# A change to a kernel

A Trainium2 kernel in raw Bass. Each change is traced through the code before it is run; then its result is given, and at the end why.

## The inputs

From the reference program:

~~~python
D_MODEL = 1024
BATCH = 1
SEQ = 1024
DEPTH = 1
A_W = D_MODEL // 2
CONV_A = 31
B_W = D_MODEL // 2
CONV_B = 3
C_HEADS = 8
C_HEAD_DIM = 64
C_W = C_HEADS * C_HEAD_DIM
Q_BLOCK = 128
M_HEADS = 4
M_HEAD_DIM = 64
M_W = M_HEADS * M_HEAD_DIM
MEM_LEN = 256
N_BRANCH = 4
ALPHA = (2.0 * DEPTH) ** 0.25
BETA = (8.0 * DEPTH) ** -0.25
LN_EPS = 1e-5
SPLITS = (
    2 * A_W, A_W,
    B_W, B_W, B_W, B_W,
    C_W, C_W, C_W, C_HEADS, C_W,
    M_W, M_W,
    N_BRANCH * D_MODEL,
)
IN_COLS = sum(SPLITS)
SPLIT_CUTS = tuple(int(c) for c in np.cumsum(SPLITS)[:-1])
kernel_name = 'hybrid_gated_conformer_shortconv_fox_memxattn'
_drawn_inputs = setup_inputs
def setup_inputs(seed: int = 0) -> dict:
    key = jax.random.key(seed)
    ks = jax.random.split(key, 20)
    f32 = jnp.float32
    nrm = lambda k, shape, scale: jax.random.normal(k, shape, f32) * scale
    return {
        'x': nrm(ks[0], (BATCH, SEQ, D_MODEL), 1.0),
        'mem': nrm(ks[1], (BATCH, MEM_LEN, D_MODEL), 1.0),
        'w_in': nrm(ks[2], (DEPTH, D_MODEL, IN_COLS), D_MODEL ** -0.5),
        'b_forget': jax.random.uniform(ks[3], (DEPTH, C_HEADS), f32, 1.0, 5.0),
        'conv_a_w': nrm(ks[4], (DEPTH, CONV_A, A_W), CONV_A ** -0.5),
        'conv_a_b': nrm(ks[5], (DEPTH, A_W), 0.02),
        'ln_a_g': 1.0 + nrm(ks[6], (DEPTH, A_W), 0.05),
        'ln_a_b': nrm(ks[7], (DEPTH, A_W), 0.02),
        'conv_b_w': nrm(ks[8], (DEPTH, CONV_B, B_W), CONV_B ** -0.5),
        'w_kv_mem': nrm(ks[9], (DEPTH, D_MODEL, 2 * M_W), D_MODEL ** -0.5),
        'mem_ln_g': 1.0 + nrm(ks[10], (D_MODEL,), 0.05),
        'mem_ln_b': nrm(ks[11], (D_MODEL,), 0.02),
        'p_a': nrm(ks[12], (DEPTH, A_W, D_MODEL), BETA * A_W ** -0.5),
        'p_b': nrm(ks[13], (DEPTH, B_W, D_MODEL), BETA * B_W ** -0.5),
        'p_c': nrm(ks[14], (DEPTH, C_W, D_MODEL), BETA * C_W ** -0.5),
        'p_m': nrm(ks[15], (DEPTH, M_W, D_MODEL), BETA * M_W ** -0.5),
        'w_out': nrm(ks[16], (DEPTH, D_MODEL, D_MODEL), BETA * D_MODEL ** -0.5),
        'ln_g': 1.0 + nrm(ks[17], (DEPTH, D_MODEL), 0.05),
        'ln_b': nrm(ks[18], (DEPTH, D_MODEL), 0.02),
    }
def setup_inputs(seed=0):
    import zlib
    import numpy as np
    out = dict(_drawn_inputs(seed))
    spreads = {}
    factors = {'mem': 5.878,
     'b_forget': 188.16,
     'conv_a_b': 64.0,
     'ln_a_g': 200.0,
     'ln_a_b': 200.0,
     'w_kv_mem': 5.636,
     'mem_ln_g': 8.0,
     'mem_ln_b': 22.44,
     'p_m': 5.514,
     'ln_b': 2.909,
     'conv_a_w': 2.865,
     'conv_b_w': 8.0,
     'p_b': 8.0,
     'p_c': 64.0}
    for name, (base, spread) in spreads.items():
        noise = np.random.default_rng([zlib.crc32(name.encode()), seed]).standard_normal(out[name].shape)
        drawn = base * np.exp(spread * noise) if base else spread * noise
        out[name] = __import__('jax').numpy.asarray(drawn.astype(out[name].dtype))
    for name, factor in factors.items():
        out[name] = (out[name] * factor).astype(out[name].dtype)
    return out
~~~

## The kernel

This version passes the check below. Parts that the changes do not touch are left out, as marked.

~~~python
from contextlib import ExitStack
import concourse.bass as bass
from concourse import mybir
F32 = mybir.dt.float32
F32R = mybir.dt.float32r
ACT = mybir.ActivationFunctionType
ALU = mybir.AluOpType
AX = mybir.AxisListType
P = 128
BIG = 1.0e30
def hybrid_mixer(nc, xT, x, mem, w_in, b_forget, conv_a_wT, conv_a_b, ln_a_g, ln_a_b, conv_b_wT,
                 w_kv_mem, mem_ln_g, mem_ln_b, p_a, p_b, p_c, p_m, w_out, ln_g, ln_b, out):
    D, T = xT.shape
    KT = D // P
    HALF = T // 2
    NT = T // P
    DT = D // P
    CONV_A, A_W = conv_a_wT.shape[1], conv_a_wT.shape[0]
    CONV_B, B_W = conv_b_wT.shape[1], conv_b_wT.shape[0]
    PAD_A, PAD_B = CONV_A - 1, CONV_B - 1
    HEADS = b_forget.shape[0]
    DH = 64
    C_W = HEADS * DH
    MEM = mem.shape[0]
    MT = MEM // P
    M_W = w_kv_mem.shape[1] // 2
    M_HEADS = M_W // DH
    CT = A_W // P
    MP = M_W // P
# ... lines 30 to 36 stand in the diff
                        ("m_q", M_W), ("m_gate", M_W), ("g", 4 * D)):
        col[name] = at
        at += width
    assert at == w_in.shape[1]
    S_C = 3
# ... lines 42 to 45 left out
    S_B = S_GM + 2 * DT
    S_GB = S_B + 4 * CT
    S_AG = S_GB + 2 * DT
    S_GA = S_AG + CT
    S_END = S_GA + 2 * DT
    BASE = (nc.sbuf_base + 63) // 64 * 64
    KB = 1024
    def at_(name, shape, dt, off):
        return nc.alloc_sbuf_tensor_at(name, shape, dt, offset=BASE + off)
    xT_hi = at_("xT_hi", [P, KT, T], F32R, 0)
    xT_lo = at_("xT_lo", [P, KT, T], F32R, 32 * KB)
# ... lines 57 to 59 left out
    z_hi = at_("z_hi", [P, CT, T], F32R, 104 * KB)
    z_lo = at_("z_lo", [P, CT, T], F32R, 88 * KB)
    z_raw = at_("z_raw", [P, CT, T], F32, 88 * KB)
# ... lines 63 to 74 left out
    q_stack = at_("q_stack", [P, 2, T], F32R, 120 * KB)
# ... lines 76 to 78 left out
    bias = at_("bias", [P, 2, T], F32, 152 * KB)
# ... lines 80 to 85 left out
    q_raw = at_("q_raw", [P, T], F32, 104 * KB)
    km_hi = at_("km_hi", [P, M_HEADS, MEM], F32R, 184 * KB)
    km_lo = at_("km_lo", [P, M_HEADS, MEM], F32R, 188 * KB)
    vm_stack = at_("vm_stack", [P, MT, M_HEADS, 2, DH], F32R, 192 * KB)
    xt = at_("xt", [P, T], F32, 196 * KB)
    sg = at_("sg", [P, T], F32, 200 * KB)
    q_stack1 = at_("q_stack1", [P, 2, T], F32R, 152 * KB)
    WA = PAD_A + T
    glu = at_("glu", [P, CT, WA], F32, 128 * KB)
    zm_raw = at_("zm_raw", [P, MP, T], F32, 144 * KB + 512)
    zm_lo = at_("zm_lo", [P, MP, T], F32R, 144 * KB + 512)
    zm_hi = at_("zm_hi", [P, MP, T], F32R, 152 * KB + 512)
    merged = at_("merged", [P, DT, T], F32, 164 * KB)
    ytmp = at_("ytmp", [P, 2, T], F32, 120 * KB)
# ... lines 100 to 110 stand in the diff
    y_tok = at_("y_tok", [P, 2, D], F32, 172 * KB)
    off = [204 * KB]
    def small(name, shape, dt=F32):
        n = 4
# ... lines 115 to 129 left out
    eps = small("eps", [P, 1])
# ... lines 131 to 143 left out
    with ctx:
        pj = ctx.enter_context(nc.psum_tensor("pj", [P, 4, HALF], F32))
        pt = ctx.enter_context(nc.psum_tensor("pt", [P, 2, HALF], F32))
        po = ctx.enter_context(nc.psum_tensor("po", [P, 2, HALF], F32))
        def sem(name):
            return ctx.enter_context(nc.semaphore(name))
# ... lines 150 to 155 left out
        s_cst = sem("constants_made")
# ... lines 157 to 162 left out
        s_pj = sem("half_accumulated")
        s_pjfree = sem("half_evacuated")
# ... lines 165 to 199 left out
        s_ca = sem("conv_steps")
        s_cb = sem("convb_steps")
        s_bt = sem("b_times_conv")
        s_yt = sem("gated_y_made")
        s_add = sem("branch_added")
# ... lines 205 to 210 stand in the diff
        s_an = sem("a_scaled")
        s_ag = sem("a_affine")
        s_at = sem("a_tanh")
        s_as = sem("a_silu_made")
        s_wo = [sem(f"wout_loaded{k}") for k in range(KT)]
        s_woh = sem("wout_hi_made")
        s_wol = sem("wout_lo_made")
        s_gh = sem("merged_hi_made")
        s_gl = sem("merged_lo_made")
        s_lnp = sem("ln_params_loaded")
        s_xtk = [sem(f"x_tok_loaded{i}") for i in range(2)]
        s_out_pj = sem("out_half_accumulated")
        s_yk = sem("residual_added")
# ... lines 224 to 233 left out
        STK_PAIR = 2 * STK_HEAD
        UNIT_STEPS = CONV_A + 1
        CONV_STEPS = 1 + 2 * CT * UNIT_STEPS
# ... lines 237 to 245 left out
        def batches(i):
            first, last = 1 - i % 2, 2 * (i // 2) + 1
# ... lines 248 to 266 left out
        def _(sp):
# ... lines 268 to 342 left out
            sp.wait_ge(s_zlo, 3 * CT + MP)
            for k in range(KT):
                sp.dma_start(wout_raw[:, k, :], w_out[k * P:(k + 1) * P, :]).then_inc(s_wo[k], 16)
# ... lines 346 to 348 left out
            sp.wait_ge(s_gl, DT)
# ... lines 350 to 361 left out
        def _(pe):
            def k_steps(s, j, h, k0, k1, bank, nk=KT, r_hi=xT_hi, r_lo=xT_lo):
                t = slice(h * HALF, (h + 1) * HALF)
                for k in range(k0, k1):
                    for e, piece in enumerate(pieces(nk)):
                        if h == 0 and k == piece.start:
                            pe.wait_ge(s_wlo, 2 * s + 1 + e)
                    nc.tensor.matmul(pj[:, bank, :], w_hi[:, j % 2, k, :], r_hi[:, k, t], start=k == 0, stop=False)
                    nc.tensor.matmul(pj[:, bank, :], w_hi[:, j % 2, k, :], r_lo[:, k, t], start=False, stop=False)
                    mm = nc.tensor.matmul(pj[:, bank, :], w_lo[:, j % 2, k, :], r_hi[:, k, t],
# ... lines 372 to 379 stand in the diff
                        pe.wait_ge(s_pjfree, 2 * s)
                    k_steps(s, j, h, 0, nk, 2 * (j % 2) + h, nk, r_hi, r_lo)
            def stream_part(s, j, n0, n1):
                for n in range(n0, n1):
                    d, h, k = n // (2 * KT), n // KT % 2, n % KT
                    if k == 0:
                        pe.wait_ge(s_pjfree, 2 * (s + d) + h - 1)
                    k_steps(s + d, j + d, h, k, k + 1, h)
            pe.wait_ge(s_wfs, 2)
            for k in range(KT):
                pe.wait_ge(s_xlo, k + 1)
                for h in range(2):
                    for r in (xT_hi, xT_lo):
                        mm = nc.tensor.matmul(po[:, h, :], wf_stack[:, k, :], r[:, k, h * HALF:(h + 1) * HALF],
                                              start=k == 0 and r is xT_hi, stop=k == KT - 1 and r is xT_lo)
                    if k == KT - 1:
                        mm.then_inc(s_f, 1)
# ... lines 397 to 399 left out
            def scores(c, u):
# ... lines 401 to 407 left out
                for k0, k1 in parts:
                    nc.tensor.matmul(scores_ps[:, k0:k1], q_stack[:, a, i * P:(i + 1) * P],
                                     k_stack_hi[:, a, k0:k1], start=True, stop=False)
                    mm = nc.tensor.matmul(scores_ps[:, k0:k1], q_stack[:, a, i * P:(i + 1) * P],
                                          k_stack_lo[:, a, k0:k1], start=False, stop=True)
                mm.then_inc(s_s, 1)
            def turn(c, u):
# ... lines 415 to 417 left out
                for n, slots in enumerate(batches(i)):
                    x_ = tb_before(u) + n
                    pe.wait_ge(s_tlo, TB_PAIR * c + x_ - 1)
                    for q, slot in enumerate(slots):
                        kt = top - slot
                        mm = nc.tensor.transpose(pt[:, x_ % 2, q * P:(q + 1) * P],
                                                 probs[:, u % 2, kt * P:(kt + 1) * P], ident[:, :])
                    mm.then_inc(s_tb, 1)
            def weigh(c, n):
# ... lines 427 to 431 left out
                for slot in range(top + 1):
                    for r in (pT_hi, pT_lo):
                        mm = nc.tensor.matmul(po[:, n % 2, 0:2 * P],
# ... lines 435 to 437 left out
                mm.then_inc(s_pv, 1)
            CUTS = [(2, 2)] * 15 + [(1, 1)]
            def pair(c, last):
                s = 4 * c
                pe.wait_ge(s_pjfree, 8 * c + 6)
                for b in range(2):
                    for k in range(4):
                        mm = nc.tensor.transpose(pt[:, b, k * P:(k + 1) * P],
                                                 v_raw[:, (4 * b + k) * P:(4 * b + k + 1) * P], ident[:, :])
                    mm.then_inc(s_tb, 1)
                for u in range(UNITS):
# ... lines 449 to 451 left out
                    stream_part(s + S_C, S_C, 4 * u + cut, 4 * u + cut2)
                    if u + 2 < UNITS or not last:
                        scores(c, u + 2)
                    stream_part(s + S_C, S_C, 4 * u + cut2, 4 * u + 4)
# ... lines 456 to 461 stand in the diff
                pe.wait_ge(s_mn, m + 1)
                for kb in range(KT // 4):
                    if n >= 2:
                        pe.wait_ge(s_mte, n - 1)
                    for k in range(4):
                        mm = nc.tensor.transpose(pt[:, n % 2, k * P:(k + 1) * P],
# ... lines 468 to 474 stand in the diff
            for c in range(MP):
                for k in range(KT):
                    mm = nc.tensor.matmul(po[:, c, 0:MEM], wkv[:, k, c * P:(c + 1) * P], memT[:, k, :],
                                          start=k == 0, stop=k == KT - 1)
                mm.then_inc(s_kv, 1)
            for m in range(MT):
                for k in range(KT):
                    mm = nc.tensor.matmul(pt[:, m, 0:M_W], memT[:, k, m * P:(m + 1) * P], wkv[:, k, M_W:2 * M_W],
                                          start=k == 0, stop=k == KT - 1)
                mm.then_inc(s_kv, 1)
            stream_tile(2, 2)
            scores(0, 0)
            scores(0, 1)
            pe.wait_ge(s_kvl, 2 * MP + MT)
            pe.wait_ge(s_pjfree, 2 * S_C)
# ... lines 490 to 493 left out
            def mscores(w):
# ... lines 495 to 499 left out
                for a in range(2):
# ... lines 501 to 503 left out
                    mm = nc.tensor.matmul(o, q, km_lo[:, 2 * m + a, :], start=False, stop=True)
                mm.then_inc(s_s, 1)
            def mweigh(g):
                pe.wait_ge(s_tlo, TB + 2 * g + 2)
                for a in range(2):
                    pe.wait_ge(s_oadd, PV + 2 * g + a - 1)
                    for t in range(MT):
                        for r in (pT_hi, pT_lo):
                            mm = nc.tensor.matmul(
# ... lines 513 to 515 left out
                    mm.then_inc(s_pv, 1)
# ... lines 517 to 519 left out
            for w in range(2 * NT):
# ... lines 521 to 524 left out
                for q in range(2 * MT):
                    mm = nc.tensor.transpose(pt[:, w % 2, q * P:(q + 1) * P],
                                             probs[:, w % 2, q * P:(q + 1) * P], ident[:, :])
                mm.then_inc(s_tb, 1)
# ... lines 529 to 533 left out
            mweigh(NT - 1)
            for j in range(2):
                stream_tile(S_GC - 2 + j, j, back=0)
            def merge(s0, nk, r_hi, r_lo, z_count):
                with pe.Fori(0, DT) as dt:
# ... lines 539 to 562 stand in the diff
                    stream_tile(S_B + 4 * ct + j, j)
            merge(S_GB, CT, z_hi, z_lo, CT + MP + CT)
            with pe.Fori(0, CT // 2) as i:
# ... lines 566 to 589 stand in the diff
                if part.start == 0:
                    act.wait_ge(s_wld[j % 2], raw_count(sh, j))
                    if free:
                        act.wait_ge(s_pj, 4 * sh + 2 * j - 2)
                for k in pieces(nk)[part]:
                    nc.scalar.activation(w_hi[:, j % 2, k, :], w_raw[:, j % 2, k, :], ACT.Copy).then_inc(s_whi, 1)
            def evac_half(s, bank, h, func, scale):
                act.wait_ge(s_pj, 2 * s + h + 1)
                if h == 0:
                    act.wait_ge(s_pjfree, 2 * s)
                nc.scalar.activation(xt[:, h * HALF:(h + 1) * HALF], pj[:, bank, :], func, scale=scale).then_inc(s_xt, 1)
            def evac(s, j, func, scale):
# ... lines 602 to 605 left out
            nc.scalar.activation(wf_stack[:, :, 0:HEADS], wf_raw[:, :, :], ACT.Copy).then_inc(s_fa, 1)
            for k in range(KT):
                act.wait_ge(s_x[k], 16)
                nc.scalar.activation(xT_hi[:, k, :], x_raw[:, k, :], ACT.Copy).then_inc(s_xhi, 1)
# ... lines 610 to 612 left out
            act.wait_ge(s_ms, MT)
            act.wait_ge(s_fix, 1)
            nc.scalar.activation(rstd[:, 0:MT], mv[:, :, 1], ACT.Sqrt, bias=eps[:, 0:1]).then_inc(s_mr, 1)
            for h in range(2):
                act.wait_ge(s_f, h + 1)
                nc.scalar.activation(f_l[:, h * HALF:(h + 1) * HALF], po[32:32 + HEADS, h, :],
                                     ACT.Copy).then_inc(s_fa, 1)
# ... lines 620 to 637 left out
            def raw_half(s, h, dst, scale):
                act.wait_ge(s_pj, 2 * s + h + 1)
                nc.scalar.activation(dst[:, h * HALF:(h + 1) * HALF], pj[:, h, :], ACT.Copy,
                                     scale=scale).then_inc(s_pjfree, 1)
# ... lines 642 to 654 left out
            def exp(c, u):
                i = u % NT
                act.wait_ge(s_sp, UNITS * c + u + 1)
                nc.scalar.activation(probs[:, u % 2, 0:(i + 1) * P], probs[:, u % 2, 0:(i + 1) * P], ACT.Exp,
                                     scale=-1.0, bias=rmin[:, u % 2, 1:2],
# ... lines 660 to 724 left out
            def mexp(w):
# ... lines 726 to 728 left out
                for a in range(2):
                    op = nc.scalar.activation(probs[:, w % 2, a * MEM:(a + 1) * MEM],
                                              pj[:, 2 + w % 2, a * MEM:(a + 1) * MEM], ACT.Exp,
                                              bias=rmin[:, w % 2, a:a + 1], accum_out=rsum[:, w % 2, a:a + 1])
# ... lines 733 to 764 left out
            for ct in range(CT):
                if ct == 0:
                    act.wait_ge(s_zpre, CT + MP)
                nc.scalar.activation(z_hi[:, ct, :], z_raw[:, ct, :], ACT.Copy).then_inc(s_zhi, 1)
            evac(S_GC - 2, 0, ACT.Tanh, 0.5)
            for m in range(MP):
                nc.scalar.activation(zm_hi[:, m, :], zm_raw[:, m, :], ACT.Copy).then_inc(s_zhi, 1)
            split_w(S_GC // 2, 0)
            def merge_step(s0, dt, nk, last=False):
# ... lines 774 to 779 left out
                if not last:
                    split_w(sh, 2, part=slice(1, 2))
            with act.Fori(0, DT) as dt:
                merge_step(S_GC, dt, CT)
            with act.Fori(0, DT) as dt:
                merge_step(S_GM, dt, MP)
            def b_step(ct, squares=False):
                s = S_B + 4 * ct
                sh = S_B // 2 + 2 * ct
                split_w(sh, 1)
                evac(s, 0, ACT.Copy, 1.0)
                split_w(sh, 2)
                if squares:
# ... lines 793 to 813 stand in the diff
                act.wait_ge(s_an, ct + 1)
                nc.scalar.activation(glu[:, ct, PAD_A:WA], glu[:, ct, PAD_A:WA], ACT.Identity,
                                     scale=lag[:, ct:ct + 1], bias=lab[:, ct:ct + 1]).then_inc(s_ag, 1)
            for ct in range(CT):
# ... lines 818 to 820 left out
                nc.scalar.activation(an_rstd[:, :], glu[:, ct, PAD_A:WA], ACT.Tanh, scale=0.5).then_inc(s_at, 1)
            with act.Fori(2, DT) as dt:
                merge_step(S_GB, dt, CT)
            act.wait_ge(s_as, CT)
            with act.Fori(0, CT // 2) as i:
                sh = S_AG // 2 + i
                for j in range(2):
                    split_w(sh, j + 1)
                    evac(S_AG + 2 * i + j, j, ACT.Tanh, 0.5)
                    act.wait_ge(s_zpre, 2 * CT + MP + 2 * i + j + 1)
                    nc.scalar.activation(z_hi[:, bass.ds(2 * i + j, 1), :].rearrange("p o t -> p (o t)"), sg[:, :],
                                         ACT.Copy).then_inc(s_zhi, 1)
            with act.Fori(0, DT - 1) as dt:
                merge_step(S_GA, dt, CT)
# ... lines 835 to 845 stand in the diff
                                     bias=eps[:, 0:1]).then_inc(s_osd, 1)
        @block.gpsimd
        def _(pool):
            def split_w(s, j, nk=KT):
                for e, k in enumerate(pieces(nk)):
                    pool.wait_ge(s_whi, 2 * s + e + 1)
                    nc.gpsimd.tensor_tensor(w_lo[:, j % 2, k, :], w_raw[:, j % 2, k, :], w_hi[:, j % 2, k, :],
                                            ALU.subtract).then_inc(s_wlo, 1)
            nc.gpsimd.memset(ident[:, :], 0.0).then_inc(s_cst, 1)
            pool.wait_ge(s_cst, 1)
            nc.gpsimd.affine_select(out=ident[:, :], in_=ident[:, :], compare_op=ALU.not_equal, fill=1.0, base=0,
                                    pattern=[[-1, P]], channel_multiplier=1).then_inc(s_cst, 1)
# ... lines 858 to 877 left out
            def pair(c, last):
# ... lines 879 to 884 left out
                pool.wait_ge(s_pjfree, 8 * c + 14)
                z = z_raw[:, bass.ds(c, 1), :].rearrange("p o t -> p (o t)")
                nc.gpsimd.tensor_tensor(z, z, sg[:, :], ALU.mult).then_inc(s_zpre, 1)
# ... lines 888 to 894 left out
                split_w(S_GC + 2 * dt + 2, 2)
            def merge_step(s0, nk, d2, last=False):
                for e in range(2):
                    dt = 2 * d2 + e
# ... lines 899 to 910 stand in the diff
            with pool.Fori(0, DT // 2) as d2:
                merge_step(S_GB, CT, d2)
            with pool.Fori(0, CT // 2) as i:
                for j in range(1, 3):
# ... lines 915 to 917 left out
            merge_step(S_GA, CT, DT // 2 - 1, last=True)
        @block.vector
        def _(dve):
            def hs(h):
                return slice(h * HALF, (h + 1) * HALF)
            def raw_evac(s, j, dst, scale=None):
                for h in range(2):
                    dve.wait_ge(s_pj, 2 * s + h + 1)
                    if scale is None:
                        nc.vector.tensor_copy(dst[:, hs(h)], pj[:, 2 * (j % 2) + h, :]).then_inc(s_pjfree, 1)
                    else:
                        nc.vector.tensor_scalar(dst[:, hs(h)], pj[:, 2 * (j % 2) + h, :], scale, None,
                                                ALU.mult).then_inc(s_pjfree, 1)
            def gate_evac(s, j, xt_count):
                for h in range(2):
                    dve.wait_ge(s_xt, xt_count + h + 1)
                    nc.vector.scalar_tensor_tensor(out=sg[:, hs(h)], in0=xt[:, hs(h)], scalar=1.0,
                                                   in1=pj[:, 2 * (j % 2) + h, :], op0=ALU.add,
                                                   op1=ALU.mult).then_inc(s_pjfree, 1)
            nc.vector.memset(wf_stack[:, :, :].bitcast(mybir.dt.uint32), 0).then_inc(s_wfs, 1)
            nc.vector.memset(eps[:, :], EPS).then_inc(s_fix, 1)
# ... lines 939 to 1020 left out
            def q_lo(a, src, dst, count):
                b, o = DH * a, DH * (1 - a)
                dve.wait_ge(s_stkh, count)
                nc.vector.tensor_tensor(dst[o:o + DH, a, :], src[b:b + DH, :], dst[b:b + DH, a, :],
                                        ALU.subtract).then_inc(s_stkl, 1)
# ... lines 1026 to 1060 left out
            def turned_lo(c, u):
                i = u % NT
                for n, slots in enumerate(batches(i)):
                    dve.wait_ge(s_thi, TB_PAIR * c + tb_before(u) + n + 1)
                    q = slice((i % 2) * P, (i % 2 + 1) * P)
                    nc.vector.tensor_tensor(
                        pT_lo[:, slots[0]:slots[-1] + 1, q],
                        pt[:, (tb_before(u) + n) % 2, 0:len(slots) * P].rearrange("p (k q) -> p k q", q=P),
                        pT_hi[:, slots[0]:slots[-1] + 1, q], ALU.subtract).then_inc(s_tlo, 1)
            def pair(c, last):
                s, stk = 4 * c, STK_PAIR * (c + 1)
                for b in range(2):
                    dve.wait_ge(s_thi, TB_PAIR * c + b + 1)
                    nc.vector.tensor_tensor(v_stack[:, :, 4 * b:4 * b + 4, 1, :].rearrange("p a k d -> p k a d"),
                                            pt[:, b, :].rearrange("p (k a d) -> p k a d", k=4, a=2),
                                            v_stack[:, :, 4 * b:4 * b + 4, 0, :].rearrange("p a k d -> p k a d"),
                                            ALU.subtract).then_inc(s_tlo, 1)
                def zc(n):
                    g = n % (NT // 2)
                    return z_raw[:, bass.ds(c, 1), g * 2 * P:(g + 1) * 2 * P].rearrange("p o t -> p (o t)")
                for k in range(1, UNITS):
                    if k + 1 < UNITS or not last:
                        biased(c, k + 1)
                    turned_lo(c, k - 1)
                    if k + 1 < UNITS or not last:
                        normalise(c, k + 1)
                    if k == 1:
                        q_lo(1, q_raw, q_stack, STK_PAIR * c + 4)
                    if k in (2, 3):
                        k_lo(1, k - 2, STK_PAIR * c + 3 + k)
                    if k == 10:
# ... lines 1092 to 1097 stand in the diff
                    if k == 14:
                        gate_half(0, sg, 2 * c + 2 * last)
                    if k % 2 and k > 1:
                        n = k // 2 - 1
                        out_add(n // (NT // 2), n, zc(n), PV_PAIR * c + n)
                if not last:
                    biased(c, UNITS + 1)
                turned_lo(c, UNITS - 1)
                gate_half(1, sg, 2 * c + 2 * last)
                if not last:
# ... lines 1108 to 1115 stand in the diff
            raw_evac(2, 2, v_raw, 0.5)
            for u in range(2):
                biased(0, u)
                normalise(0, u)
# ... lines 1120 to 1123 left out
            def mmax(w):
                dve.wait_ge(s_s, UN + w + 1)
                nc.vector.tensor_reduce(rmin[:, w % 2, :], pj[:, 2 + w % 2, :].rearrange("p (a k) -> p a k", a=2),
# ... lines 1127 to 1129 left out
            def mnormalise(w):
                dve.wait_ge(s_e, UN + w + 1)
                nc.vector.reciprocal(rinv[:, w % 2, :], rsum[:, w % 2, :]).then_inc(s_ri, 1)
# ... lines 1133 to 1138 left out
            def mturned_lo(w):
                dve.wait_ge(s_thi, TB + w + 1)
                q = slice((w % 2) * P, (w % 2 + 1) * P)
                nc.vector.tensor_tensor(pT_lo[:, 0:2 * MT, q], pt[:, w % 2, :].rearrange("p (k q) -> p k q", q=P),
                                        pT_hi[:, 0:2 * MT, q], ALU.subtract).then_inc(s_tlo, 1)
# ... lines 1144 to 1197 left out
            def conv_taps(ct, h, taps, unit):
                for n in taps:
# ... lines 1200 to 1212 left out
                    else:
                        dve.wait_ge(s_ca, 1 + UNIT_STEPS * unit + n - 1)
                        op = nc.vector.scalar_tensor_tensor(out=acc, in0=src, scalar=cwk[:, n:n + 1], in1=acc,
                                                            op0=ALU.mult, op1=ALU.add)
                    op.then_inc(s_ca, 1)
            def conv_sum(ct, h, unit):
                dst = glu[:, bass.ds(ct, 1), PAD_A + h * HALF:PAD_A + (h + 1) * HALF].rearrange("p o t -> p (o t)")
                dve.wait_ge(s_ca, 1 + UNIT_STEPS * unit + CONV_A)
                nc.vector.tensor_tensor(dst, sg[:, 0:HALF], sg[:, HALF:T], ALU.add).then_inc(s_ca, 1)
            def merge_step(s0, x0, d2, first=False, fresh=False, adds=0, conv=None):
                cuts = [range(0, CONV_A // 2), range(CONV_A // 2, CONV_A)]
                for e in range(2):
# ... lines 1225 to 1227 left out
                    for h in range(2):
# ... lines 1229 to 1232 left out
                        dve.wait_ge(s_pj, 2 * (s0 + 2 * dt + 1) + h + 1)
                        dst = merged[:, bass.ds(dt, 1), hs(h)].rearrange("p o t -> p (o t)") if first else ytmp[:, e, hs(h)]
                        nc.vector.scalar_tensor_tensor(out=dst, in0=xt[:, hs(h)], scalar=1.0, in1=pj[:, 2 + h, :],
                                                       op0=ALU.add, op1=ALU.mult).then_inc(s_pjfree, 2)
                if conv is not None:
                    conv_sum(d2, conv[0], conv[1] + d2)
            dve.wait_ge(s_pjfree, 2 * S_GC)
            with dve.Fori(0, DT // 2) as d2:
                merge_step(S_GC, X_GC, d2, first=True, conv=(1, 0))
# ... lines 1242 to 1253 stand in the diff
                x0 = X_B + 4 * ct
                dve.wait_ge(s_xt, x0 + 2)
                for h in range(2):
                    dve.wait_ge(s_pj, 2 * (s + 1) + h + 1)
                    nc.vector.tensor_tensor(prod[:, PAD_B + h * HALF:PAD_B + (h + 1) * HALF], pj[:, 2 + h, :],
                                            xt[:, hs(h)], ALU.mult).then_inc(s_pjfree, 2)
                nc.vector.tensor_copy(cwk[:, 0:CONV_B], cwb[:, bass.ds(ct, 1), :].rearrange("p o t -> p (o t)")
                                      ).then_inc(s_cb, 1)
                dve.wait_ge(s_pjfree, 2 * s + 4)
# ... lines 1263 to 1272 left out
                for h in range(2):
                    dve.wait_ge(s_pj, 2 * (s + 3) + h + 1)
                    nc.vector.tensor_tensor(bz[:, hs(h)], pj[:, 2 + h, :], cv[:, hs(h)], ALU.mult).then_inc(s_pjfree, 1)
                dve.wait_ge(s_pjfree, 2 * s + 8)
                nc.vector.scalar_tensor_tensor(out=bz[:, :], in0=bz[:, :], scalar=0.5, in1=sg[:, :],
                                               op0=ALU.mult, op1=ALU.mult).then_inc(s_zpre, 1)
                dve.wait_ge(s_zhi, CT + MP + ct + 1)
                nc.vector.tensor_tensor(z_lo[:, bass.ds(ct, 1), :].rearrange("p o t -> p (o t)"), bz[:, :],
# ... lines 1281 to 1287 stand in the diff
                v = glu[:, ct, PAD_A:WA]
                nc.vector.tensor_tensor(v, v, an_rstd[:, :], ALU.mult).then_inc(s_an, 1)
            merge_step(S_GB, X_GB, 0, adds=DT)
            for ct in range(CT):
                v = glu[:, ct, PAD_A:WA]
                dve.wait_ge(s_at, ct + 1)
                nc.vector.scalar_tensor_tensor(out=v, in0=an_rstd[:, :], scalar=1.0, in1=v, op0=ALU.add,
                                               op1=ALU.mult).then_inc(s_as, 1)
            with dve.Fori(1, DT // 2) as d2:
                merge_step(S_GB, X_GB, d2, adds=DT)
            dve.wait_ge(s_as, CT)
            with dve.Fori(0, CT // 2) as i:
                for j in range(2):
                    ct = 2 * i + j
                    dve.wait_ge(s_zlo, 2 * CT + MP + ct)
                    gate_evac(S_AG + ct, j, X_AG + 2 * ct)
                    dve.wait_ge(s_pjfree, 2 * (S_AG + ct + 1))
                    v = glu[:, bass.ds(ct, 1), PAD_A:WA].rearrange("p o t -> p (o t)")
                    nc.vector.scalar_tensor_tensor(out=sg[:, :], in0=sg[:, :], scalar=0.25, in1=v,
                                                   op0=ALU.mult, op1=ALU.mult).then_inc(s_zpre, 1)
                    dve.wait_ge(s_zhi, 2 * CT + MP + ct + 1)
                    nc.vector.tensor_tensor(z_lo[:, bass.ds(ct, 1), :].rearrange("p o t -> p (o t)"), sg[:, :],
                                            z_hi[:, bass.ds(ct, 1), :].rearrange("p o t -> p (o t)"),
                                            ALU.subtract).then_inc(s_zlo, 1)
# ... lines 1312 to 1322 stand in the diff
                q = t % 2
                if t >= 2:
                    dve.wait_ge(s_store[q], 16 * (t // 2))
                dve.wait_ge(s_xtk[q], 16 * (t // 2 + 1))
                for h in range(2):
                    dve.wait_ge(s_out_pj, 2 * t + h + 1)
                    nc.vector.scalar_tensor_tensor(out=y_tok[:, q, hs(h)], in0=x_tok[:, q, hs(h)], scalar=ALPHA,
                                                   in1=pj[:, (2 * t + h) % 4, :], op0=ALU.mult,
# ... lines 1331 to 1338 left out
                nc.vector.reciprocal(rinv[:, q, 0:1], rstd[:, q:q + 1]).then_inc(s_ors, 1)
                nc.vector.scalar_tensor_tensor(out=y_tok[:, q, :], in0=y_tok[:, q, :], scalar=mv[:, q, 0:1],
                                               in1=lng_b[:, :], op0=ALU.subtract, op1=ALU.mult).then_inc(s_t1, 1)
# ... lines 1342 to 1369 left out
~~~

## The check

Each version is built for the chip and then run in the instruction-level simulator with its race detector on. The run must end, and the outputs must be finite and agree with the reference within bounds. A version can fail by a data race, a semaphore race, a deadlock, NaN or inf, wrong values, a read of memory that it has not written, or a refusal by the build. The simulator fills memory that was never written with NaN and refuses most reads of bytes that still belong to an earlier tile.

## Change 1, to the kernel above

~~~diff
--- before.py
+++ after.py
@@ -30,7 +30,7 @@
     QSCALE = DH ** -0.5
     ALPHA = 2.0 ** 0.25
     EPS = 1e-5
-    assert A_W == B_W == C_W == CT * P and CT == 4 and NT == 8 and MT == 2 and MP == 2
+    assert A_W == B_W == C_W == CT * P and A_W & (A_W - 1) == 0 and CT == 4 and NT == 8 and MT == 2 and MP == 2
     col, at = {}, 0
     for name, width in (("a_u", A_W), ("a_v", A_W), ("a_gate", A_W), ("b_h", B_W), ("b_b", B_W), ("b_c", B_W),
                         ("b_gate", B_W), ("q", C_W), ("k", C_W), ("v", C_W), ("f", HEADS), ("c_gate", C_W),
@@ -100,11 +100,13 @@
     prod = at_("prod", [P, PAD_B + T], F32, 144 * KB + 512)
     cv = at_("cv", [P, T], F32, 149 * KB)
     bz = at_("bz", [P, T], F32, 153 * KB)
-    ones_ln = at_("ones_ln", [P, P], F32, 157 * KB)
+    ones_ln = at_("ones_ln", [P, P], F32R, 157 * KB)
     an_rstd = at_("an_rstd", [P, T], F32, 149 * KB)
     wout_raw = at_("wout_raw", [P, KT, D], F32, 128 * KB)
     wout_lo = at_("wout_lo", [P, KT, D], F32R, 128 * KB)
     wout_hi = at_("wout_hi", [P, KT, D], F32R, 88 * KB)
+    wout_hi0 = at_("wout_hi0", [P, D], F32R, 160 * KB)
+    merged_hi0 = at_("merged_hi0", [P, T], F32R, 200 * KB)
     lng_b = at_("lng_b", [P, D], F32, 120 * KB)
     lnb_b = at_("lnb_b", [P, D], F32, 124 * KB)
     x_tok = at_("x_tok", [P, 2, D], F32, 164 * KB)
@@ -205,6 +207,8 @@
         s_lnm = sem("ln_mean_accumulated")
         s_lnc = sem("ln_centred")
         s_sq = sem("ln_squared")
+        s_ah = sem("ln_operand_hi_made")
+        s_al = sem("ln_operand_lo_made")
         s_lnv = sem("ln_var_accumulated")
         s_sd = sem("ln_std")
         s_rs = sem("ln_rstd")
@@ -372,8 +376,8 @@
                                           start=False, stop=k == nk - 1)
                 if k1 == nk:
                     mm.then_inc(s_pj, 1)
-            def stream_tile(s, j, nk=KT, r_hi=xT_hi, r_lo=xT_lo, back=3):
-                for h in range(2):
+            def stream_tile(s, j, nk=KT, r_hi=xT_hi, r_lo=xT_lo, back=3, halves=range(2)):
+                for h in halves:
                     if back == 3:
                         pe.wait_ge(s_pjfree, 2 * s + h - 3)
                     elif back == 0 and h == 0:
@@ -456,6 +460,7 @@
                     if u % 2 == 0 and u:
                         weigh(c, u // 2 - 1)
                 weigh(c, UNITS // 2 - 1)
+            stream_tile(1, 1, back=None, halves=range(0, 1))
             pe.wait_ge(s_cst, 2)
             n = 0
             for m in range(MT):
@@ -468,7 +473,7 @@
                                                  mem_sb[:, m, (4 * kb + k) * P:(4 * kb + k + 1) * P], ident[:, :])
                     mm.then_inc(s_mt, 1)
                     n += 1
-            stream_tile(1, 1, back=None)
+            stream_tile(1, 1, back=None, halves=range(1, 2))
             pe.wait_ge(s_mte, n)
             pe.wait_ge(s_wkv, 16)
             pe.wait_ge(s_fv, 1)
@@ -539,24 +544,23 @@
                     stream_tile(s0 + 2 * dt, 0)
                     pe.wait_ge(s_zlo, z_count)
                     stream_tile(s0 + 2 * dt + 1, 1, nk, r_hi, r_lo)
+            def channel_mean(bank, done):
+                for h in range(2):
+                    for ct in range(CT):
+                        for r in (z_hi, z_lo):
+                            mm = nc.tensor.matmul(bank[:, h, :], ones_ln[:, :], r[:, ct, h * HALF:(h + 1) * HALF],
+                                                  start=ct == 0 and r is z_hi, stop=ct == CT - 1 and r is z_lo)
+                    mm.then_inc(done, 1)
             merge(S_GC, CT, z_hi, z_lo, CT)
             merge(S_GM, MP, zm_hi, zm_lo, CT + MP)
             stream_tile(S_B, 0)
             pe.wait_ge(s_cst, 3)
-            pe.wait_ge(s_ca, CONV_STEPS)
-            for h in range(2):
-                for ct in range(CT):
-                    mm = nc.tensor.matmul(pt[:, h, :], ones_ln[:, :], glu[:, ct, PAD_A + h * HALF:PAD_A + (h + 1) * HALF],
-                                          start=ct == 0, stop=ct == CT - 1)
-                mm.then_inc(s_lnm, 1)
+            pe.wait_ge(s_al, CT)
+            channel_mean(pt, s_lnm)
             for j in range(1, 3):
                 stream_tile(S_B + j, j)
-            pe.wait_ge(s_sq, CT)
-            for h in range(2):
-                for ct in range(CT):
-                    mm = nc.tensor.matmul(po[:, h, :], ones_ln[:, :], z_raw[:, ct, h * HALF:(h + 1) * HALF],
-                                          start=ct == 0, stop=ct == CT - 1)
-                mm.then_inc(s_lnv, 1)
+            pe.wait_ge(s_al, 2 * CT)
+            channel_mean(po, s_lnv)
             stream_tile(S_B + 3, 3)
             with pe.Fori(1, CT) as ct:
                 for j in range(4):
@@ -566,24 +570,35 @@
                 for j in range(2):
                     stream_tile(S_AG + 2 * i + j, j)
             merge(S_GA, CT, z_hi, z_lo, CT + MP + 2 * CT)
-            def out_steps(n, k):
+            def out_step(n, k, part):
                 tk, c = slice(n // 2 * P, (n // 2 + 1) * P), slice(n % 2 * HALF, (n % 2 + 1) * HALF)
-                nc.tensor.matmul(pj[:, n % 4, :], xT_hi[:, k, tk], wout_hi[:, k, c], start=k == 0, stop=False)
-                nc.tensor.matmul(pj[:, n % 4, :], xT_lo[:, k, tk], wout_hi[:, k, c], start=False, stop=False)
-                mm = nc.tensor.matmul(pj[:, n % 4, :], xT_hi[:, k, tk], wout_lo[:, k, c],
-                                      start=False, stop=k == KT - 1)
-                if k == KT - 1:
+                m_hi = xT_hi[:, k, tk] if k else merged_hi0[:, tk]
+                o_hi = wout_hi[:, k, c] if k else wout_hi0[:, c]
+                m, o = ((m_hi, o_hi), (m_hi, wout_lo[:, k, c]), (xT_lo[:, k, tk], o_hi))[part]
+                mm = nc.tensor.matmul(pj[:, n % 4, :], m, o, start=k == 0 and part == 0, stop=k == KT - 1 and part == 2)
+                if k == KT - 1 and part == 2:
                     mm.then_inc(s_out_pj, 1)
-            pe.wait_ge(s_pjfree, 2 * S_END)
-            for k in range(KT):
-                pe.wait_ge(s_gl, k + 1)
-                pe.wait_ge(s_wol, k + 1)
-                for n in range(4):
-                    out_steps(n, k)
+            for k in range(KT - 1):
+                pe.wait_ge(s_gh, k + 1)
+                for part in range(3):
+                    if part:
+                        pe.wait_ge((s_wol, s_gl)[part - 1], k + 1)
+                    for n in (0, 2, 1, 3):
+                        if k == 0 and part == 0 and n == 0:
+                            pe.wait_ge(s_pjfree, 2 * S_END - 2)
+                        elif k == 0 and part == 0 and n == 1:
+                            pe.wait_ge(s_pjfree, 2 * S_END)
+                        out_step(n, k, part)
+            pe.wait_ge(s_wol, KT)
+            pe.wait_ge(s_gl, KT)
+            for n in range(4):
+                for part in range(3):
+                    out_step(n, KT - 1, part)
             for n in range(4, 2 * NT):
                 pe.wait_ge(s_yk, n - 3)
                 for k in range(KT):
-                    out_steps(n, k)
+                    for part in range(3):
+                        out_step(n, k, part)
         @block.scalar
         def _(act):
             def split_w(sh, j, nk=KT, free=True, part=slice(0, 2)):
@@ -793,21 +808,24 @@
                     for t in range(CT):
                         act.wait_ge(s_lnc, t + 1)
                         nc.scalar.activation(z_raw[:, t, :], glu[:, t, PAD_A:WA], ACT.Square).then_inc(s_sq, 1)
+                        act.wait_ge(s_sq, t + 1)
+                        nc.scalar.activation(z_hi[:, t, :], z_raw[:, t, :], ACT.Copy).then_inc(s_ah, 1)
                 split_w(sh, 3)
                 evac(s + 2, 2, ACT.Tanh, 0.5)
                 split_w(sh, 4)
                 act.wait_ge(s_zpre, CT + MP + ct + 1)
                 nc.scalar.activation(z_hi[:, bass.ds(ct, 1), :].rearrange("p o t -> p (o t)"), bz[:, :],
                                      ACT.Copy).then_inc(s_zhi, 1)
+            for ct in range(CT):
+                act.wait_ge(s_ca, CONV_STEPS - UNIT_STEPS * (CT - 1 - ct))
+                nc.scalar.activation(z_hi[:, ct, :], glu[:, ct, PAD_A:WA], ACT.Copy).then_inc(s_ah, 1)
             b_step(0, squares=True)
             with act.Fori(1, CT) as ct:
                 b_step(ct)
             act.wait_ge(s_lnv, 2)
-            act.wait_ge(s_pjfree, 2 * S_GB)
             for h in range(2):
-                op = nc.scalar.activation(xt[:, h * HALF:(h + 1) * HALF], po[:, h, :], ACT.Sqrt, bias=eps[:, 0:1])
+                op = nc.scalar.activation(sg[:, h * HALF:(h + 1) * HALF], po[:, h, :], ACT.Sqrt, bias=eps[:, 0:1])
             op.then_inc(s_sd, 1)
-            act.wait_ge(s_rs, 1)
             for dt in range(2):
                 merge_step(S_GB, dt, CT)
             for ct in range(CT):
@@ -835,11 +853,13 @@
             merge_step(S_GA, DT - 1, CT, last=True)
             for k in range(KT):
                 act.wait_ge(s_wo[k], 16)
-                if k == 0:
+                if k == 1:
                     act.wait_ge(s_pj, 2 * S_END)
-                nc.scalar.activation(wout_hi[:, k, :], wout_raw[:, k, :], ACT.Copy).then_inc(s_woh, 1)
+                nc.scalar.activation(wout_hi[:, k, :] if k else wout_hi0[:, :], wout_raw[:, k, :],
+                                     ACT.Copy).then_inc(s_woh, 1)
                 act.wait_ge(s_add, 3 * DT if k == KT - 1 else 2 * DT + k + 1)
-                nc.scalar.activation(xT_hi[:, k, :], merged[:, k, :], ACT.Copy, scale=0.5).then_inc(s_gh, 1)
+                nc.scalar.activation(xT_hi[:, k, :] if k else merged_hi0[:, :], merged[:, k, :], ACT.Copy,
+                                     scale=0.5).then_inc(s_gh, 1)
             for t in range(NT):
                 act.wait_ge(s_mvr, t + 1)
                 nc.scalar.activation(rstd[:, t % 2:t % 2 + 1], mv[:, t % 2, 1:2], ACT.Sqrt,
@@ -899,12 +919,17 @@
                     split_w(s0 + 2 * dt + 1, 1, nk)
                     if not (last and e == 1):
                         split_w(s0 + 2 * dt + 2, 2)
+                    else:
+                        pool.wait_ge(s_woh, 1)
+                        nc.gpsimd.tensor_tensor(wout_lo[:, 0, :], wout_raw[:, 0, :], wout_hi0[:, :],
+                                                ALU.subtract).then_inc(s_wol, 1)
                     pool.wait_ge(s_pjfree, 2 * (s0 + 2 * dt + 2))
                     md = merged[:, bass.ds(dt, 1), :].rearrange("p o t -> p (o t)")
                     nc.gpsimd.tensor_tensor(md, md, ytmp[:, e, :], ALU.add).then_inc(s_add, 1)
             with pool.Fori(0, DT // 2) as d2:
                 merge_step(S_GM, MP, d2)
-            nc.gpsimd.memset(ones_ln[:, :], 1.0 / A_W).then_inc(s_cst, 1)
+            nc.gpsimd.memset(ones_ln[:, :].bitcast(mybir.dt.uint32), (127 - (A_W.bit_length() - 1)) << 23
+                             ).then_inc(s_cst, 1)
             with pool.Fori(0, CT) as ct:
                 for j in range(1, 5):
                     split_w(S_B + 4 * ct + j, j)
@@ -1092,6 +1117,8 @@
                         q_lo(0, q_raw, q_stack, stk + 1)
                     if k in (11, 12) and not last:
                         k_lo(0, k - 11, stk + k - 9)
+                    if k == 15 and last:
+                        q_lo(1, q_raw, q_stack, stk + 2)
                     h = k // 2 % 2 ^ 1
                     if k in (10, 12) and last:
                         gate_half(h, v_raw, 2 * c)
@@ -1108,8 +1135,6 @@
                     normalise(c, UNITS + 1)
                 n = UNITS // 2 - 1
                 out_add(1, n, zc(n), PV_PAIR * c + n)
-                if last:
-                    q_lo(1, q_raw, q_stack, stk + 2)
             q_lo(0, q_raw, q_stack, 1)
             for half in range(2):
                 k_lo(0, half, 2 + half)
@@ -1242,12 +1267,19 @@
             merge_step(S_GM, X_GM, 0, fresh=True, conv=(0, CT))
             with dve.Fori(1, DT // 2) as d2:
                 merge_step(S_GM, X_GM, d2, conv=(0, CT))
+            for ct in range(CT):
+                dve.wait_ge(s_ah, ct + 1)
+                nc.vector.tensor_tensor(z_lo[:, ct, :], glu[:, ct, PAD_A:WA], z_hi[:, ct, :],
+                                        ALU.subtract).then_inc(s_al, 1)
             dve.wait_ge(s_lnm, 2)
             for ct in range(CT):
                 for h in range(2):
                     v = glu[:, ct, PAD_A + h * HALF:PAD_A + (h + 1) * HALF]
                     op = nc.vector.tensor_tensor(v, v, pt[:, h, :], ALU.subtract)
                 op.then_inc(s_lnc, 1)
+            for ct in range(CT):
+                dve.wait_ge(s_ah, CT + ct + 1)
+                nc.vector.tensor_tensor(z_lo[:, ct, :], z_raw[:, ct, :], z_hi[:, ct, :], ALU.subtract).then_inc(s_al, 1)
             nc.vector.memset(prod[:, 0:PAD_B], 0.0).then_inc(s_cb, 1)
             with dve.Fori(0, CT) as ct:
                 s = S_B + 4 * ct
@@ -1281,7 +1313,7 @@
                                         z_hi[:, bass.ds(ct, 1), :].rearrange("p o t -> p (o t)"),
                                         ALU.subtract).then_inc(s_zlo, 1)
             dve.wait_ge(s_sd, 1)
-            nc.vector.reciprocal(an_rstd[:, :], xt[:, :]).then_inc(s_rs, 1)
+            nc.vector.reciprocal(an_rstd[:, :], sg[:, :]).then_inc(s_rs, 1)
             dve.wait_ge(s_rs, 1)
             dve.wait_ge(s_lnc, CT)
             for ct in range(CT):
@@ -1312,11 +1344,16 @@
             with dve.Fori(0, DT // 2) as d2:
                 merge_step(S_GA, X_GA, d2, adds=2 * DT)
             for k in range(KT):
-                dve.wait_ge(s_woh, k + 1)
-                nc.vector.tensor_tensor(wout_lo[:, k, :], wout_raw[:, k, :], wout_hi[:, k, :],
-                                        ALU.subtract).then_inc(s_wol, 1)
+                if k:
+                    dve.wait_ge(s_woh, k + 1)
+                    dve.wait_ge(s_wol, k)
+                    nc.vector.tensor_tensor(wout_lo[:, k, :], wout_raw[:, k, :], wout_hi[:, k, :],
+                                            ALU.subtract).then_inc(s_wol, 1)
+                else:
+                    dve.wait_ge(s_pj, 2 * S_END)
                 dve.wait_ge(s_gh, k + 1)
-                nc.vector.scalar_tensor_tensor(out=xT_lo[:, k, :], in0=merged[:, k, :], scalar=0.5, in1=xT_hi[:, k, :],
+                nc.vector.scalar_tensor_tensor(out=xT_lo[:, k, :], in0=merged[:, k, :], scalar=0.5,
+                                               in1=xT_hi[:, k, :] if k else merged_hi0[:, :],
                                                op0=ALU.mult, op1=ALU.subtract).then_inc(s_gl, 1)
             dve.wait_ge(s_lnp, 32)
             for t in range(NT):
~~~

### Trace

1. The hunks in order.
   - The assert gains a power-of-two test on A_W.
   - `ones_ln` becomes F32R. `wout_hi0` (160 KB) and `merged_hi0` (200 KB) appear.
   - New semaphores are `s_ah` and `s_al`.
   - `stream_tile` gains `halves`, and tile 1 is split around the mem transposes.
   - `channel_mean` replaces both fp32 LN sums, into `pt` and `po`.
   - `out_steps` becomes `out_step`, with new part and bank order.
   - ACT gains hi copies into `z_hi`. The Sqrt output moves from `xt` to `sg`, and two waits go.
   - The ACT tail uses `wout_hi0` and `merged_hi0`. Pool makes `wout_lo[:, 0]` and a bit-pattern memset.
   - DVE moves one `q_lo`, adds two `z_lo` loops, reads `sg` in the reciprocal and alters its tail.

2. Constant. A_W = 512, `bit_length()` is 10, and (127-9)<<23 = 118·2^23 is the bit pattern of 2^-9 = 1/512. The integer is exact in fp32, so an immediate carried as fp32 does not spoil it. The bitcast write into an F32R tensor has the form already used for `wf_stack`. Pool writes at 157 KB inside old `zm_hi`. Its last S_GM trip waited for `s_pjfree` 2*(S_GM+16), so PE has finished reading `zm_hi`.

3. Split of tile 1. Half 0 carries the `s_wlo` waits and half 1 has none, which is right because `h == 0` already waited. Banks are 2 and 3. Could half 0 now wait for weights that ACT or Pool make only after mem transposes? Their order lies in left-out lines 610-612, 620-637 and 858-877, so this cannot be settled here. No printed line shows such a dependence.

4. LN mean, counts. `conv_sum` in S_GM for channel ct ends at 1+UNIT_STEPS*(CT+ct+1). The ACT wait `CONV_STEPS - UNIT_STEPS * (CT - 1 - ct)` equals the same number: ct=0 gives 1+5U, ct=3 gives 1+8U. ACT writes `z_hi[:, ct, :]` after its S_GM merge steps. Those waited on `s_pj` beyond every S_GC tile, so PE's old reads of `z_hi` and `z_lo` are over. DVE writes `z_lo` after `s_ah` ct+1, and PE waits `s_al` 4. DVE subtracts the mean from `glu` only after `s_lnm` 2, which follows ACT's copy of `glu`. Ordered.

5. LN variance. `z_raw` and `z_lo` share 88 KB. ACT's Square into `z_raw[:, t]` waits `s_lnc` t+1, which follows `s_lnm` 2, so PE has read the mean's `z_lo`. ACT then waits for its own `s_sq` t+1 before copying to `z_hi`. DVE waits `s_ah` 4+ct+1 and subtracts in place with equal indices, so no element is read after it is replaced. PE waits `s_al` 8.
   New hazard: the variance reads `z_hi`, and `b_step(0)` later writes `z_hi[:, 0]`. That write waits `s_zpre` CT+MP+1, made after DVE's `s_pj` wait on tile S_B+3. PE streams that tile after `channel_mean(po, s_lnv)`, and the Trainium skill's TensorE page states that matmuls complete in program order. This closes the `z_lo` rewrite as well.

6. Cycle at the variance? DVE now holds before its B loop until `s_ah` 8. ACT reaches the squares after `split_w(sh, 1)`, `evac(S_B, 0)` and `split_w(sh, 2)`, whose printed waits are `s_wld` for the weight loads, `s_pj` up to 2*S_B+2 and `s_pjfree` 2*S_B. PE has produced tile S_B before the mean. PE may stall at S_B+2 on `s_pjfree` 2*S_B+1, which the DVE B loop supplies. ACT's squares need nothing of that tile. No cycle.

7. Sqrt into `sg`. The last B reader of `sg` is the `bz` op for ct=3, incrementing `s_zpre` to CT+MP+4; ACT's `b_step(3)` waited for that. DVE reads `sg` after `s_sd`, and its next write to `sg` is its own `gate_evac` in S_AG. With `s_pjfree` 2*S_GB and `s_rs` removed, is `xt` rewritten too soon? `evac_half(S_GB, …)` itself waits `s_pjfree` 2*S_GB when h is 0, covering every B-phase read of `xt`, and the reciprocal no longer reads `xt`.

8. `q_lo(1, …)` at k=15, last pair. It writes `q_stack[:, 1]`. `biased(c, 15)` ran at k=14 and consumes unit 15's scores, the last ones when `last`. Can `s_stkh` stk+2 arrive without DVE's later work? `turn(15)` needs `s_tlo` through unit 14, which `turned_lo(c, 14)` supplies earlier in the same trip, and normalise(15) ran at k=14. ACT's place for this stack copy is left out (660-724). A dependence on `turned_lo(15)` or `gate_half(1)` would hang, but none is printed.

9. Tail, memory. `wout_hi0` is 160-164 KB: past `wout_raw` (128-160) and below `merged` (164). The printed aliases there, such as `zm_hi` to 160.5, are dead. `merged_hi0` is `sg`'s bytes. `sg`'s last readers precede `s_zlo` full, and PE's S_GA merge waits that before its second tile, hence before ACT's later evacs. `small` starts at 204 KB, exactly past it.

10. Tail, producers. ACT k=0 writes only the two new buffers, so it needs no `s_pj` 2*S_END. At k=1 it waits for that before `wout_hi[:, 1]` (over `z_lo`) and `xT_hi[:, 1]`. Pool waits `s_woh` 1, then overwrites `wout_raw[:, 0]` in place after ACT's read. ACT reaches this after its last merge step, for which Pool's splits were already issued, so Pool does not block it. `s_wol`: Pool gives 1; DVE waits `s_wol` k before incrementing to k+1, so each value has one source order. DVE k=0 waits `s_pj` 2*S_END before `xT_lo[:, 0]`. ACT k=7 waits `s_add` 3*DT, from Pool's last add.

11. Tail, PE. In `merge_step`, DVE adds 2 to `s_pjfree` per half. At 2*S_END-2, half 0 is consumed: bank 2 directly and bank 0 through `xt`. The order (0, 2, 1, 3) uses exactly those first, and n=1 waits 2*S_END for banks 1 and 3. Part 0 waits only `s_gh` k+1; does that cover `wout_hi`? ACT issues the `wout_hi` copy before the merged copy. The PSUM page calls the ScalarE queue strict FIFO, and the printed Sqrt pair signalled by `op.then_inc(s_sd, 1)` leans on the same in-order completion. Part 1 waits `s_wol`, part 2 `s_gl`. start falls at k=0 part 0 and stop at k=7 part 2, once per bank. The products are hi·hi, hi·lo and lo·hi. For k=7, `s_gl` 8 implies `s_gh` 8. `s_out_pj` rises in n order 0..3, as DVE expects.

12. Weighing. No printed line yields a fault. The riskiest new access is the variance's read of `z_hi` against the B-branch rewrite, closed by DVE's `s_pj` wait on tile S_B+3 ahead of `s_zpre`. The residual risk is a hang through the left-out orders of steps 3 and 8. A pass is forecast.

Verdict before the run: it passes the check (chance of passing: 84 in 100).

### Result

The version passed the check.

## Why change 1 passed

A near version failed with a data race:

~~~text
PsumBankConflict: PSUM bank conflict (core 0): DVE READ(pj) and the earlier PE WRITE(pj) both use PSUM bank 1, partitions 0-31, and nothing orders them: the earlier instruction is PE instruction #5743 and engine DVE is only synchronized with PE instructions through #5742.
Prior Instruction I-3892 :  PE Matmult out=[dt.float32@pj_set+512:[[2048, 128], [1, 512]]] in=[dt.float32r@wout_hi_100_set+7680:[[8192, 128], [1, 512]], dt.float32r@xT_lo_50_set+7168:[[8192, 128], [1, 128]]] start_tensor_calc=False stop_tensor_calc=True tile_size=(128, 128) tile_position=(0, 0)  update:S[out_half_accumulated]++1
[cut]
~~~

From that version to this one:

~~~diff
--- before.py
+++ after.py
@@ -579,5 +579,5 @@
                 if k == KT - 1 and part == 2:
                     mm.then_inc(s_out_pj, 1)
-            for k in range(KT):
+            for k in range(KT - 1):
                 pe.wait_ge(s_gh, k + 1)
                 for part in range(3):
@@ -585,9 +585,14 @@
                         pe.wait_ge((s_wol, s_gl)[part - 1], k + 1)
                     for n in (0, 2, 1, 3):
-                        if k == 0 and part == 0 and n % 2 == 0:
+                        if k == 0 and part == 0 and n == 0:
                             pe.wait_ge(s_pjfree, 2 * S_END - 2)
-                        elif k == 0 and part == 0:
+                        elif k == 0 and part == 0 and n == 1:
                             pe.wait_ge(s_pjfree, 2 * S_END)
                         out_step(n, k, part)
+            pe.wait_ge(s_wol, KT)
+            pe.wait_ge(s_gl, KT)
+            for n in range(4):
+                for part in range(3):
+                    out_step(n, KT - 1, part)
             for n in range(4, 2 * NT):
                 pe.wait_ge(s_yk, n - 3)
@@ -819,9 +824,7 @@
                 b_step(ct)
             act.wait_ge(s_lnv, 2)
-            act.wait_ge(s_pjfree, 2 * S_GB)
             for h in range(2):
-                op = nc.scalar.activation(xt[:, h * HALF:(h + 1) * HALF], po[:, h, :], ACT.Sqrt, bias=eps[:, 0:1])
+                op = nc.scalar.activation(sg[:, h * HALF:(h + 1) * HALF], po[:, h, :], ACT.Sqrt, bias=eps[:, 0:1])
             op.then_inc(s_sd, 1)
-            act.wait_ge(s_rs, 1)
             for dt in range(2):
                 merge_step(S_GB, dt, CT)
@@ -1311,5 +1314,5 @@
                                         ALU.subtract).then_inc(s_zlo, 1)
             dve.wait_ge(s_sd, 1)
-            nc.vector.reciprocal(an_rstd[:, :], xt[:, :]).then_inc(s_rs, 1)
+            nc.vector.reciprocal(an_rstd[:, :], sg[:, :]).then_inc(s_rs, 1)
             dve.wait_ge(s_rs, 1)
             dve.wait_ge(s_lnc, CT)
~~~

The place where it could most easily break is `s_out_pj`: one counter shared by four banks, while DVE waits `2 * t + h + 1` and then reads `pj[:, (2 * t + h) % 4, :]`. The count therefore names a bank only if the increments come in bank order 0, 1, 2, 3. This version keeps that with `for n in range(4):` around `for part in range(3):` for k = 7, after the waits `s_wol, KT` and `s_gl, KT`. The order (0, 2, 1, 3) is kept only for k = 0 to 6, which signal nothing.

The near version ran k = 7 in that loop as well. Its stop matmuls then increment for banks 0, 2, 1, 3, so DVE's wait for 2 is met by bank 2. The message fits exactly: the unordered write is to `pj_set+512`, bank 1, with `stop_tensor_calc=True`, and `xT_lo` offset 7168 = 7·1024. It is PE #5743, while DVE is synchronized only through #5742, the bank 2 stop just before it.

The deciding rule comes from the code (count against bank index) and the message. The PSUM skill page supports it: accesses by two engines to one bank and quadrant must be ordered. The near version's other differences, `sg` for `xt` and the `s_pjfree` condition on n, are not tied to this message.

The trace in hindsight. The forecast was right. Step 11 decided it: the increments rise "in n order 0..3, as DVE expects". Step 12 ranked a different access as riskiest, so the trace checked the line but did not single it out. Recounted: the wait for ct = 0 is 1+5U, tile S_B+2 waits 2*S_B+1, and `wout_hi0` spans 160 to 164 KB. Steps 3 and 8 rested on left-out orders, and step 7's count of `xt` readers partly did too; the pass settles for the simulator that no hang or race came of them. Step 11's inference from strict FIFO to completion of the `wout_hi` copy before `s_gh` is accepted by the checker; a run on the chip is not run.

To carry over. When a change reorders matmuls over several PSUM banks that share one completion semaphore, write out the order of the stop matmuls' increments and match each count to the bank its waiter then reads.
